# A change to a kernel

A Trainium2 kernel in Tile. Each change is traced through the code before it is run; then its result is given, and at the end why.

## The inputs

From the reference program:

~~~python
D_MODEL = 1024
BATCH = 1
SEQ = 256
DEPTH = 2
BLOCK_Q = 128
ROPE_THETA = 500000.0
ROPE_FRAC = 4
HA = 4
DA = 128
HB = 4
DB = 128
KV_LATENT = 256
HI = 8
DI = 64
TOPK_MAX = 256
HC = 4
DC = 64
DCV = 128
D_FF = 2816
CONV_W = 3
ALPHA = (2 * DEPTH) ** 0.25
BETA = (8 * DEPTH) ** -0.25
LN_EPS = 1e-5
RMS_EPS = 1e-6
IN_WIDTHS = (HA * DA, HA * DA, HA * DA, HA,
             HB * DB, KV_LATENT, HI * DI, DI, HI,
             HC * 2 * DC, HC * 2 * DC, HC * DCV)
D_IN = sum(IN_WIDTHS)
kernel_name = 'fox_dsa_diff_gated_hybrid'
_drawn_inputs = setup_inputs
def setup_inputs(seed: int = 0) -> dict:
    key = jax.random.key(seed)
    ks = jax.random.split(key, 26)
    f32 = jnp.float32
    def nrm(k, shape, fan_in, gain=1.0):
        return jax.random.normal(k, shape, f32) * (gain * fan_in ** -0.5)
    def gain_vec(k, shape):
        return 1.0 + 0.02 * jax.random.normal(k, shape, f32)
    def small(k, shape):
        return 0.02 * jax.random.normal(k, shape, f32)
    x = jax.random.normal(ks[0], (BATCH, SEQ, D_MODEL), f32)
    offs = jax.random.randint(ks[1], (BATCH, 1), 0, SEQ, dtype=jnp.int32)
    positions = offs + jnp.arange(SEQ, dtype=jnp.int32)[None, :]
    b_f = jnp.linspace(2.0, 6.0, HA, dtype=f32)[None, :] + 0.1 * jax.random.normal(ks[4], (DEPTH, HA), f32)
    return {
        'x': x,
        'positions': positions,
        'ln_in_g': gain_vec(ks[2], (D_MODEL,)),
        'ln_in_b': small(ks[3], (D_MODEL,)),
        'w_in': nrm(ks[5], (DEPTH, D_MODEL, D_IN), D_MODEL),
        'b_f': b_f,
        'kv_norm_g': gain_vec(ks[6], (DEPTH, KV_LATENT)),
        'w_ukv': nrm(ks[7], (DEPTH, KV_LATENT, 2 * DB), KV_LATENT),
        'lam_qk': 0.1 * jax.random.normal(ks[8], (DEPTH, 4, DC), f32),
        'diff_norm_g': gain_vec(ks[9], (DEPTH, DCV)),
        'w_gate': nrm(ks[10], (DEPTH, D_MODEL, 3 * D_MODEL), D_MODEL),
        'w_br_a': nrm(ks[11], (DEPTH, HA * DA, D_MODEL), HA * DA, BETA),
        'w_br_b': nrm(ks[12], (DEPTH, HB * DB, D_MODEL), HB * DB, BETA),
        'w_br_c': nrm(ks[13], (DEPTH, HC * DCV, D_MODEL), HC * DCV, BETA),
        'w_out': nrm(ks[14], (DEPTH, D_MODEL, D_MODEL), D_MODEL, BETA),
        'ln1_g': gain_vec(ks[15], (DEPTH, D_MODEL)),
        'ln1_b': small(ks[16], (DEPTH, D_MODEL)),
        'w_up': nrm(ks[17], (DEPTH, D_MODEL, 2 * D_FF), D_MODEL),
        'conv_w': nrm(ks[18], (DEPTH, CONV_W, D_FF), CONV_W),
        'conv_b': small(ks[19], (DEPTH, D_FF)),
        'w_down': nrm(ks[20], (DEPTH, D_FF, D_MODEL), D_FF, BETA),
        'ln2_g': gain_vec(ks[21], (DEPTH, D_MODEL)),
        'ln2_b': small(ks[22], (DEPTH, D_MODEL)),
    }
def setup_inputs(seed=0):
    import zlib
    import numpy as np
    out = dict(_drawn_inputs(seed))
    spreads = {}
    factors = {'kv_norm_g': 8.0, 'lam_qk': 8.0, 'diff_norm_g': 8.0, 'conv_b': 8.0}
    for name, (base, spread) in spreads.items():
        noise = np.random.default_rng([zlib.crc32(name.encode()), seed]).standard_normal(out[name].shape)
        drawn = base * np.exp(spread * noise) if base else spread * noise
        out[name] = __import__('jax').numpy.asarray(drawn.astype(out[name].dtype))
    for name, factor in factors.items():
        out[name] = (out[name] * factor).astype(out[name].dtype)
    return out
~~~

## The kernel

This version passes the check below. Parts that the changes do not touch are left out, as marked.

~~~python
import math
from contextlib import ExitStack
import numpy as np
import concourse.bass as bass
import concourse.tile as tile
from concourse import mybir
from concourse._compat import with_exitstack
F32 = mybir.dt.float32
R32 = mybir.dt.float32r
BF16 = mybir.dt.bfloat16
I32 = mybir.dt.int32
AF = mybir.ActivationFunctionType
ALU = mybir.AluOpType
AX = mybir.AxisListType
P = 128
D = 1024
KD = D // P
S = 256
DEPTH = 2
TOPK = 64
LATENT = 256
D_FF = 2816
NPAIR = D_FF // 256
NFT = D_FF // P
ALPHA = (2 * DEPTH) ** 0.25
LN_EPS = 1e-5
RMS_EPS = 1e-6
OFF = dict(aq=0, ak=512, av=1024, af=1536, bq=1540, bc=2052, biq=2308, bik=2820,
           biw=2884, cq=2892, ck=3404, cv=3916)
NG1 = 332
MASKED = -1.0e38
PICKED = -3.0e38
PICK_T = -2.0e38
C_ID, C_TRI, C_M01, C_INVF, C_COL, C_BM, C_W = 0, 128, 256, 512, 528, 534, 538
HL_BUFS = 16
RAW_BUFS = 4
# ... lines 37 to 39 left out
SM_BUFS = 28
# ... lines 41 to 59 left out
    def add(n, kts, cols=512, k0=0):
        step = 2 if cols <= 512 else 1
        for k in range(k0, k0 + kts, step):
            plan.append((n, k, step, cols))
# ... lines 64 to 86 left out
class Stream:
    def __init__(self, nc, ve, sc, clocks, flat, raw_pool, hl_pool, plan):
        self.nc, self.flat, self.raw_pool, self.hl_pool = nc, flat, raw_pool, hl_pool
        self.ve, self.sc, self.clocks = ve, sc, clocks
        self.hold = False
# ... lines 92 to 94 left out
        for (_, _, kts, cols) in plan:
            n = kts * cols
            c = len(self.chunks)
            self.chunks.append((off, n))
            off += P * n
# ... lines 100 to 104 left out
    def dma(self):
        if self.next_dma < len(self.chunks):
            c = self.next_dma
            off, n = self.chunks[c]
            t = self.raw_pool.tile([P, 1024], F32, name=f"raw{c}", tag="raw")
            src = bass.AP(tensor=self.flat.tensor, offset=off, ap=[[n, P], [1, n]])
            self.nc.sync.dma_start(t[:, :n], src)
            self.dma_clk = max(self.dma_clk, self.split_at.get(c - RAW_BUFS, 0)) + 1600
            self.clocks.done[t.name] = self.dma_clk + 2000
            self.raw[c] = t
            self.next_dma += 1
    def split(self, lo=None):
        i = self.next_split
        if i >= len(self.items):
            return
        c, q, w = self.items[i]
        t = self.hl_pool.tile([P, 2, 512], R32, name=f"hl{i}", tag="hl")
        r = self.raw[c][:, q:q + w]
        clk = self.clocks.clk
        clk["ACT"] = max(clk["ACT"], self.free_at.get(i - HL_BUFS, 0))
        self.sc.activation(t[:, 0, :w], r, AF.Copy)
        (lo or self.ve).tensor_tensor(t[:, 1, :w], r, t[:, 0, :w].bitcast(F32), ALU.subtract)
        self.hl[i] = t
        self.next_split += 1
        if i + 1 == len(self.items) or self.items[i + 1][0] != c:
            del self.raw[c]
            self.split_at[c] = clk["DVE"]
            self.dma()
    def take(self):
        t = self.hl[self.used]
        self.used += 1
        return t
    def free(self, n=1):
        for _ in range(n):
            del self.hl[self.freed]
            self.free_at[self.freed] = self.clocks.clk["PE"]
            self.freed += 1
        self.refill(2 * n)
    def refill(self, most, lo=None):
        while not self.hold and most > 0 and self.next_split < self.freed + HL_BUFS and self.next_split < len(self.items):
            self.split(lo)
            most -= 1
class Clocks:
    def __init__(self):
        self.clk = dict(PE=0.0, DVE=0.0, ACT=0.0, POOL=0.0)
        self.done = {}
# ... lines 151 to 166 left out
    def note(self, eng, op, args, kw):
        aps = [x for x in list(args) + list(kw.values()) if isinstance(x, bass.AP)]
        if not aps:
            return
        out = aps[0]
# ... lines 172 to 179 left out
    def now(self, eng):
        return max(self.clk[eng], self.clk["PE"])
class Engine:
    def __init__(self, real, key, clocks):
        self.real, self.key, self.clocks = real, key, clocks
    def __getattr__(self, op):
        f = getattr(self.real, op)
        def call(*args, **kw):
            f(*args, **kw)
            self.clocks.note(self.key, op, args, kw)
        return call
class Tasks:
    def __init__(self, clocks):
        self.live = []
        self.att = 0
        self.clocks = clocks
    def add(self, g):
        self.live.append(g)
    def tick(self, idle=0):
        self.clocks.clk["PE"] += idle
        for g in list(self.live):
            try:
                next(g)
            except StopIteration:
                self.live.remove(g)
    def until(self, cond):
        n = 0
        while not cond():
            self.tick(300)
            n += 1
            assert n < 2000
def par(*gens):
    gens = list(gens)
    while gens:
        for g in list(gens):
            try:
                next(g)
            except StopIteration:
                gens.remove(g)
        if gens:
            yield
@with_exitstack
def tile_hybrid(ctx: ExitStack, tc: tile.TileContext, a: dict, out: bass.AP):
    nc = tc.nc
    clocks = Clocks()
    ve, sc = Engine(nc.vector, "DVE", clocks), Engine(nc.scalar, "ACT", clocks)
    pe, gp = Engine(nc.tensor, "PE", clocks), Engine(nc.gpsimd, "POOL", clocks)
    cpool = ctx.enter_context(tc.tile_pool(name="cpool", bufs=1))
    rawp = ctx.enter_context(tc.tile_pool(name="rawp", bufs=RAW_BUFS))
    hlp = ctx.enter_context(tc.tile_pool(name="hlp", bufs=HL_BUFS))
    hp = ctx.enter_context(tc.tile_pool(name="hp", bufs=1))
    op = ctx.enter_context(tc.tile_pool(name="op", bufs=3))
    s4 = ctx.enter_context(tc.tile_pool(name="s4", bufs=S4_BUFS))
    s2 = ctx.enter_context(tc.tile_pool(name="s2", bufs=S2_BUFS))
    s1 = ctx.enter_context(tc.tile_pool(name="s1", bufs=S1_BUFS))
    ss = ctx.enter_context(tc.tile_pool(name="ss", bufs=SM_BUFS))
    accp = ctx.enter_context(tc.tile_pool(name="accp", bufs=4, space=bass.MemoryType.PSUM))
    attp = ctx.enter_context(tc.tile_pool(name="attp", bufs=4, space=bass.MemoryType.PSUM))
    ctx.enter_context(tc.manual_schedule())
    T = Tasks(clocks)
    plan, downs = stream_plan()
    W = Stream(nc, ve, sc, clocks, a["w"], rawp, hlp, plan * DEPTH)
    uid = [0]
    def nm(s):
        uid[0] += 1
        return f"{s}_{uid[0]}"
    def acc():
        return accp.tile([P, 512], F32, name=nm("acc"), tag="acc")
    def att():
        while T.att >= 4:
            yield
        T.att += 1
        return attp.tile([P, 512], F32, name=nm("att"), tag="att")
    def att_free():
        T.att -= 1
    def t4(shape, dt=F32, n="t4"):
        return s4.tile(shape, dt, name=nm(n), tag="s4")
    def t2(shape, dt=F32, n="t2"):
        return s2.tile(shape, dt, name=nm(n), tag="s2")
    def small(shape, n="sm"):
        return ss.tile(shape, F32, name=nm(n), tag="sm")
    def t1(shape, n, dt=F32):
        return s1.tile(shape, dt, name=nm(n), tag="s1")
    def bc_load(t, src, n, off=0):
        gp.dma_start(t, bass.AP(tensor=src.tensor, offset=off, ap=[[0, P], [1, n]]))
    def ready(eng, *aps, slack=0):
        while any(clocks.done.get(x.name, 0) > clocks.now(eng) + slack for x in aps):
            yield
    def mm(o, l, r, start, stop=True):
        pe.matmul(o, l, r, start=start, stop=stop, skip_group_check=True)
    def mm3(o, lh, ll, rh, rl, start, stop):
        mm(o, lh, rh, start, False)
        mm(o, ll, rh, False, False)
        mm(o, lh, rl, False, stop)
    h = [[hp.tile([P, 512], F32, name=f"h{t}{q}") for q in range(2)] for t in range(2)]
    cst = cpool.tile([P, C_W], F32, name="cst")
    posi = cpool.tile([P, 2], I32, name="posi")
    xv = a["x"].rearrange("o (t p) d -> p (o t) d", p=P)
    for t in range(2):
        for q in range(2):
            nc.sync.dma_start(h[t][q], xv[:, t, 512 * q:512 * q + 512])
    sc.dma_start(posi, a["positions"].rearrange("o (t p) -> p (o t)", p=P))
    sc.dma_start(cst, a["cst"])
    for _ in range(RAW_BUFS):
        W.dma()
    lng = hp.tile([P, D], F32, name="lng0", tag="lng")
    lnb = hp.tile([P, D], F32, name="lnb0", tag="lnb")
    bc_load(lng, a["ln_in_g"], D)
    bc_load(lnb, a["ln_in_b"], D)
    bf = cpool.tile([P, DEPTH, 4], F32, name="bf")
    kvg = cpool.tile([P, DEPTH, LATENT], F32, name="kvg")
    lamq = t2([P, DEPTH, 256], n="lamq")
    nlam = cpool.tile([P, DEPTH], F32, name="nlam")
    dg = cpool.tile([P, DEPTH, P], F32, name="dg")
    convp = cpool.tile([P, DEPTH, NFT, 4], F32, name="convp")
    bc_load(bf, a["b_f"], DEPTH * 4)
    bc_load(kvg, a["kv_norm_g"], DEPTH * LATENT)
    bc_load(lamq, a["lam_qk"], DEPTH * 256)
    bc_load(dg, a["diff_norm_g"], DEPTH * P)
    gp.dma_start(convp, a["convp"])
    ident = cst[:, C_ID:C_ID + P]
    tri = cst[:, C_TRI:C_TRI + P]
    negid = cpool.tile([P, P], BF16, name="negid")
    m01 = cpool.tile([P, 256], BF16, name="m01")
    m38 = cpool.tile([P, 256], F32, name="m38")
    ones = cpool.tile([P, P], F32, name="ones")
    half_pi = cpool.tile([P, 1], F32, name="half_pi")
    mhalf = cpool.tile([P, 8], F32, name="mhalf")
    ve.memset(ones, 1.0)
    ve.memset(half_pi, math.pi / 2)
    ve.memset(mhalf, -0.5)
    ve.tensor_scalar(negid, ident, MASKED, None, ALU.mult)
    ve.tensor_copy(m01, cst[:, C_M01:C_M01 + 256])
    ve.tensor_scalar(m38, cst[:, C_M01:C_M01 + 256], MASKED, None, ALU.mult)
    posf = cpool.tile([P, 2], F32, name="posf")
    ang = cpool.tile([P, 2, 16], F32, name="ang")
    rn = cpool.tile([P, 2, 16], F32, name="rn")
    cc16 = cpool.tile([P, 2, 32], F32, name="cc16")
    sn16 = cpool.tile([P, 2, 32], F32, name="sn16")
    cc8 = cpool.tile([P, 2, 16], F32, name="cc8")
    sn8 = cpool.tile([P, 2, 16], F32, name="sn8")
    rope_tab = {16: (cc8, sn8), 32: (cc16, sn16)}
    def rotary_tables():
        ve.tensor_copy(posf, posi)
        for t in range(2):
            ve.tensor_scalar(ang[:, t, :], cst[:, C_INVF:C_INVF + 16], posf[:, t:t + 1], None, ALU.mult)
        ve.tensor_scalar(rn, ang, 1.0 / (2 * math.pi), 12582912.0, ALU.mult, ALU.add)
        ve.tensor_scalar(rn, rn, 12582912.0, None, ALU.subtract)
        c1 = 6.28125
        c2 = float(np.float32(np.float32((2 * math.pi - c1) * 2 ** 20).astype(np.int64) / 2.0 ** 20))
        c3 = float(np.float32(2 * math.pi - c1 - c2))
        for c in (c1, c2, c3):
            ve.scalar_tensor_tensor(ang, rn, -c, ang, ALU.mult, ALU.add)
        ve.tensor_scalar(ang, ang, 3.1415925, -3.1415925, ALU.min, ALU.max)
        sc.activation(sn16[:, :, 16:32], ang, AF.Sin)
        ve.scalar_tensor_tensor(ang, ang, -1.0, ang, ALU.mult, ALU.min)
        sc.activation(cc16[:, :, 0:16], ang, AF.Sin, bias=half_pi)
        ve.tensor_scalar(sn16[:, :, 0:16], sn16[:, :, 16:32], -1.0, None, ALU.mult)
        ve.tensor_copy(cc16[:, :, 16:32], cc16[:, :, 0:16])
        for q in range(2):
            ve.tensor_copy(cc8[:, :, 8 * q:8 * q + 8], cc16[:, :, 0:16:2])
            ve.tensor_copy(sn8[:, :, 8 * q:8 * q + 8], sn16[:, :, 16 * q:16 * q + 16:2])
    def lambdas():
        for l in range(DEPTH):
            lam_init = 0.8 - 0.6 * math.exp(-0.3 * l)
            lpr = t1([P, 2, 64], "lpr")
            lsum = small([P, 2], "lsum")
            lq = lamq[:, l, :].rearrange("p (a b c) -> p a b c", a=2, b=2)
            ve.tensor_tensor(lpr, lq[:, :, 0, :], lq[:, :, 1, :], ALU.mult)
            ve.tensor_reduce(lsum, lpr, AX.X, ALU.add)
            sc.activation(lsum, lsum, AF.Exp)
            ve.scalar_tensor_tensor(nlam[:, l:l + 1], lsum[:, 1:2], lam_init, lsum[:, 0:1],
                                    ALU.subtract, ALU.subtract)
            ve.tensor_scalar(dg[:, l, :], dg[:, l, :], 1.0 - lam_init, None, ALU.mult)
    def new_hT():
        return (hp.tile([P, KD, S], R32, name=nm("hTh"), tag="hTh"),
                hp.tile([P, KD, S], R32, name=nm("hTl"), tag="hTl"))
    def ln_half(tb, q, st, bank=None):
        hs = h[tb][q]
        if bank is not None:
            ve.scalar_tensor_tensor(hs, hs, ALPHA, bank, ALU.mult, ALU.add)
        ve.bn_stats(st[:, q, :], hs)
    def ln_apply(tb, st, g, b):
        mv = small([P, 2], "mv")
        ve.bn_aggr(mv, st)
        ve.tensor_scalar(mv[:, 1:2], mv[:, 1:2], LN_EPS, None, ALU.add)
        rs = small([P, 1], "rs")
        gp.tensor_tensor(rs, mv[:, 1:2], mhalf[:, :1], ALU.pow)
        y = h[tb]
        for q in range(2):
            ve.scalar_tensor_tensor(y[q], y[q], mv[:, 0:1], g[:, 512 * q:512 * q + 512], ALU.subtract, ALU.mult)
        for q in range(2):
            ve.scalar_tensor_tensor(y[q], y[q], rs, b[:, 512 * q:512 * q + 512], ALU.mult, ALU.add)
    def transpose4(dst, src, n=4):
        for i in range(n):
            pe.transpose(dst[:, i * P:(i + 1) * P], src[:, i * P:(i + 1) * P], ident)
    def split_out(hi, lo, src):
        sc.activation(hi, src, AF.Copy)
        ve.tensor_tensor(lo, src, hi.bitcast(F32), ALU.subtract)
    def ln_tail(tb, st, hT, g, b, flag):
        ln_apply(tb, st, g, b)
        for q in range(2):
            yield from ready("PE", h[tb][q])
            bk = yield from att()
            transpose4(bk, h[tb][q])
            split_out(hT[0][:, 4 * q:4 * q + 4, tb * P:(tb + 1) * P],
                      hT[1][:, 4 * q:4 * q + 4, tb * P:(tb + 1) * P],
                      bk.rearrange("p (k t) -> p k t", k=4))
            att_free()
        flag.add(tb)
    def unit_x(lhs, kts, ncols):
        bk = [acc(), acc()]
        for k in range(kts):
            w = W.take()
            for tb in range(2):
                lh, ll = lhs(k, tb)
                mm3(bk[tb][:, :ncols], lh, ll, w[:, 0, :ncols], w[:, 1, :ncols], k == 0, k == kts - 1)
                T.tick()
            W.free()
        return bk
    def unit_x_tbfirst(lhs, kts, ncols, ready=None):
        bk = [acc(), acc()]
        ws = [W.take() for _ in range(kts)]
        for tb in range(2):
            if ready:
                T.until(lambda: tb in ready)
            for k in range(kts):
                lh, ll = lhs(k, tb)
                mm3(bk[tb][:, :ncols], lh, ll, ws[k][:, 0, :ncols], ws[k][:, 1, :ncols], k == 0, k == kts - 1)
                if tb == 1:
                    W.free()
                T.tick()
        return bk
    def unit_w(hT, bks):
        for k in range(KD):
            w = W.take()
            for i in range(4):
                o = bks[i // 2][:, (i % 2) * 256:(i % 2) * 256 + 256]
                l = w[:, :, i * P:(i + 1) * P]
                first = k == 0 and i % 2 == 0
                mm(o, l[:, 0, :], hT[0][:, k, :], first, False)
                mm(o, l[:, 1, :], hT[0][:, k, :], False, False)
                mm(o, l[:, 0, :], hT[1][:, k, :], False, k == KD - 1)
                if i % 2:
                    T.tick()
            W.free()
    def rope(s, H, rot):
        cc, sn = rope_tab[rot]
        hf = rot // 2
        x = s.rearrange("p t (h d) -> p t h d", h=H)
        u = t1([P, 2, H, rot], "ru")
        v = t1([P, 2, H, rot], "rv")
        def b(tab):
            return tab.unsqueeze(2).broadcast_to([P, 2, H, tab.shape[-1]])
        ve.tensor_tensor(u, x[:, :, :, 0:rot], b(cc), ALU.mult)
        ve.tensor_tensor(v[:, :, :, 0:hf], x[:, :, :, hf:rot], b(sn[:, :, 0:hf]), ALU.mult)
        ve.tensor_tensor(v[:, :, :, hf:rot], x[:, :, :, 0:hf], b(sn[:, :, hf:rot]), ALU.mult)
        ve.tensor_tensor(x[:, :, :, 0:rot], u, v, ALU.add)
    def layer(l, hT, hflag):
        F = {}
        wu = t2([P, 2, 256], n="wu")
        gp.dma_start(wu, a["w_ukv"][l])
        lhs = lambda k, tb: (hT[0][:, k, tb * P:(tb + 1) * P], hT[1][:, k, tb * P:(tb + 1) * P])
        def evac(bk, ncols=512):
            s = t4([P, 2, ncols])
            for tb in range(2):
                sc.activation(s[:, tb, :], bk[tb][:, :ncols], AF.Copy)
            return s
        def task_g1(g1):
            ssq = small([P, 2], "ssq")
            junk = t2([P, LATENT])
            for tb in range(2):
                sc.activation(junk, g1[:, tb, :LATENT], AF.Square, accum_out=ssq[:, tb:tb + 1])
            ve.tensor_scalar(ssq, ssq, 1.0 / LATENT, RMS_EPS, ALU.mult, ALU.add)
            rr = small([P, 2], "rr")
            gp.tensor_tensor(rr, ssq, mhalf[:, :2], ALU.pow)
            ki = g1[:, :, 256:320]
            rope(ki, 1, 16)
            kd = t2([P, 2, 2, 64])
            for q in range(2):
                ve.tensor_copy(kd[:, :, q, :], ki)
            biw = small([P, 2, 8], "biw")
            ve.tensor_scalar(biw, g1[:, :, 320:328], 8 ** -0.5, None, ALU.mult)
            F["biw"] = biw
            kvn = t2([P, 2, LATENT])
            for tb in range(2):
                ve.scalar_tensor_tensor(kvn[:, tb, :], g1[:, tb, :LATENT], rr[:, tb:tb + 1],
                                        kvg[:, l, :], ALU.mult, ALU.mult)
            z = small([P, 2, 4], "z")
            e = small([P, 2, 4], "e")
            u = small([P, 2, 4], "u")
            d = small([P, 2, 4], "d")
            lf = small([P, 2, 4], "lf")
            ve.tensor_tensor(z, g1[:, :, 328:332],
                             bf[:, l, :].unsqueeze(1).broadcast_to([P, 2, 4]), ALU.add)
            ve.scalar_tensor_tensor(e, z, -1.0, z, ALU.mult, ALU.min)
            sc.activation(e, e, AF.Exp)
            wul = t4([P, 2, 2, 256], R32)
            split_out(wul[:, 0], wul[:, 1], wu)
            yield from ready("DVE", e)
            ve.tensor_scalar(u, e, 1.0, None, ALU.add)
            ve.tensor_scalar(d, u, 1.0, None, ALU.subtract)
            ve.tensor_tensor(d, e, d, ALU.subtract)
            sc.activation(e, u, AF.Ln)
            ve.reciprocal(u, u)
            ve.tensor_tensor(d, d, u, ALU.mult)
            ve.tensor_tensor(e, e, d, ALU.add)
            ve.scalar_tensor_tensor(lf, z, 0.0, e, ALU.min, ALU.subtract)
            lf16 = small([P, 2, 16], "lf16")
            ve.tensor_copy(lf16.rearrange("p t (h j) -> p t h j", j=4),
                           lf.unsqueeze(3).broadcast_to([P, 2, 4, 4]))
            yield from ready("PE", kvn, kd, lf16)
            bk = yield from att()
            for k in range(2):
                for tb in range(2):
                    pe.transpose(bk[:, k * 256 + tb * P:k * 256 + tb * P + P], kvn[:, tb, k * P:(k + 1) * P], ident)
            bi = yield from att()
            for tb in range(2):
                pe.transpose(bi[:, tb * P:(tb + 1) * P], kd[:, tb].rearrange("p a b -> p (a b)"), ident)
            c16 = bi[0:16, 256:512]
            mm(c16[:, 0:P], lf16[:, 0, :], tri, False)
            mm(c16[:, P:256], lf16[:, 0, :], ones, False)
            mm(c16[:, P:256], lf16[:, 1, :], tri, False)
            yield from ready("ACT", bk, bi)
            kvT = t4([P, 2, 2, 256], R32)
# ... lines 505 to 515 left out
            augR = t4([16, 4, 256], R32, "augR")
            col = lambda i: cst[0:16, C_COL + i:C_COL + i + 1]
            ve.tensor_copy(chr_, c16)
            ve.tensor_copy(ch, chr_.bitcast(F32))
            ve.tensor_tensor(cl, c16, ch, ALU.subtract)
            att_free()
            ve.tensor_scalar(t_, ch, col(0), col(2), ALU.mult, ALU.add)
# ... lines 523 to 525 left out
            for q in range(4):
                ve.tensor_scalar(augR[:, q, :], ch, cst[0:16, C_BM + q:C_BM + q + 1], None, ALU.mult)
            F["aug"] = (augL, augR)
            yield from ready("PE", kvT, wul)
            bk = yield from att()
            for tb in range(2):
                for k in range(2):
                    ts = slice(tb * P, (tb + 1) * P)
                    mm3(bk[:, tb * 256:tb * 256 + 256], kvT[:, 0, k, ts], kvT[:, 1, k, ts],
                        wul[:, 0, k, :], wul[:, 1, k, :], tb == 0 and k == 0, True)
            yield from ready("ACT", bk)
            kv = t2([P, 2, 256])
# ... lines 538 to 540 left out
            vb = cpool.tile([P, 2, P], F32, name=nm("vb"), tag="vb")
# ... lines 542 to 545 left out
            for tb in range(2):
                pe.transpose(bk[:, tb * P:(tb + 1) * P], kv[:, tb, 0:P], ident)
            yield from ready("ACT", bk)
            kbT = cpool.tile([P, 256], F32, name=nm("kbT"), tag="kbT")
            sc.activation(kbT, bk[:, 0:256], AF.Copy)
            att_free()
            F["kbT"] = kbT
        def task_rope_T(s, H, rot, scale, key):
            yield from ready("DVE", s)
            rope(s, H, rot)
            yield from ready("PE", s)
            o = t4([P, 4, 256])
            def job(tb):
                bk = yield from att()
                transpose4(bk, s[:, tb, :])
                yield from ready("ACT", bk)
                sc.activation(o[:, :, tb * P:(tb + 1) * P], bk.rearrange("p (k t) -> p k t", k=4),
                              AF.Copy, scale=scale)
                att_free()
            yield from par(job(0), job(1))
            F[key] = o
        def need(*keys):
            while any(k not in F for k in keys):
                yield
            for k in keys:
                yield from ready("PE", *(F[k] if isinstance(F[k], tuple) else (F[k],)))
        def task_index():
# ... lines 573 to 578 left out
            def job(qb, hs):
                kw = P * (qb + 1)
                bk = yield from att()
                for n, i in enumerate(hs):
                    o = 64 * (i % 2)
                    mm(bk[:, n * kw:(n + 1) * kw], qiT[o:o + 64, i // 2, qb * P:(qb + 1) * P],
                       kiT[o:o + 64, 0:kw], n == 0)
                yield from ready("ACT", bk)
# ... lines 587 to 602 left out
            sb0 = cpool.tile([P, P], BF16, name=nm("sb0"), tag="sb0")
            sb1 = cpool.tile([P, 256], BF16, name=nm("sb1"), tag="sb1")
            ve.scalar_tensor_tensor(sb0, s0, PICK_T, m01[:, P:256], ALU.is_gt, ALU.add)
            ve.scalar_tensor_tensor(sb1, s1, PICK_T, m01, ALU.is_gt, ALU.add)
            F["sel"] = (sb0, sb1)
        def softmax4(emit, p0, p1, rinv, norm=True):
            def job(qb, ms):
                kw = P * (qb + 1)
# ... lines 611 to 629 left out
        def emit_causal(bk, qb, nmap):
            if qb == 0:
                mm(bk.rearrange("p (n k) -> p n k", n=4), negid,
                   m01[:, P:256].unsqueeze(1).broadcast_to([P, 4, P]), True)
            else:
                v = bk.rearrange("p (n k) -> p n k", n=2)
                mm(v[:, :, P:256], negid, m01[:, P:256].unsqueeze(1).broadcast_to([P, 2, P]), True)
        def transpose_p(p0, p1, q0, q1):
            def job(src, dst, eng):
                bk = yield from att()
                for m in range(4):
                    pe.transpose(bk[:, m * P:(m + 1) * P], src[:, m, :], ident)
                yield from ready("ACT" if eng == 0 else "DVE", bk)
                v = bk.rearrange("p (m t) -> p m t", m=4)
                if eng == 0:
                    sc.activation(dst, v, AF.Copy)
                else:
                    ve.tensor_copy(dst, v)
                att_free()
            yield from par(job(p0, q0[:, :, 0:P], 0), job(p1[:, :, 0:P], q0[:, :, P:256], 1),
                           job(p1[:, :, P:256], q1, 0))
        def pv(q0, q1, vals, key):
            oT = op.tile([P, 2, 4, 256], R32, name=nm("oT"), tag="oT")
            def job(m0):
                bk = yield from att()
                for n in range(2):
                    m = m0 + n
                    mm(bk[:, n * 256:n * 256 + 256], vals(0, m), q0[:, m, :], n == 0)
                    mm(bk[:, n * 256 + P:n * 256 + 256], vals(1, m), q1[:, m, :], False)
                yield from ready("ACT", bk)
                split_out(oT[:, 0, m0:m0 + 2, :], oT[:, 1, m0:m0 + 2, :],
                          bk.rearrange("p (n t) -> p n t", n=2))
                att_free()
            yield from par(job(0), job(2))
            F[key] = oT
        def task_B():
            yield from need("sel", "qbT", "kbT", "vb")
            qbT, kbT, vb, sel = F["qbT"], F["kbT"], F["vb"], F["sel"]
            def emit(bk, qb, ms):
                kw = P * (qb + 1)
                mm(bk.rearrange("p (n k) -> p n k", n=len(ms)), negid,
                   sel[qb].unsqueeze(1).broadcast_to([P, len(ms), kw]), True)
                for n, m in enumerate(ms):
                    mm(bk[:, n * kw:(n + 1) * kw], qbT[:, m, qb * P:(qb + 1) * P], kbT[:, 0:kw], False)
            yield from attend(emit, lambda kb, m: vb[:, kb, :], "oB")
        def attend(emit, vals, key):
            p0 = t2([P, 4, P], n="p0")
            p1 = t4([P, 4, 256], n="p1")
            rinv = small([P, 2, 4], "rinv")
            yield from softmax4(emit, p0, p1, rinv)
            yield from ready("PE", p0, p1)
            q0 = t4([P, 4, 256], n="q0")
            q1 = t2([P, 4, P], n="q1")
            yield from transpose_p(p0, p1, q0, q1)
            yield from ready("PE", q0, q1)
            yield from pv(q0, q1, vals, key)
        def task_A():
            yield from need("qaT", "kaT", "av", "aug")
            qaT, kaT, av = F["qaT"], F["kaT"], F["av"]
            augL, augR = F["aug"]
            def emit(bk, qb, ms):
                kw = P * (qb + 1)
                emit_causal(bk, qb, len(ms))
                mm(bk.rearrange("p (n k) -> p n k", n=len(ms)), augL[:, qb * P:(qb + 1) * P],
                   augR[:, ms[0]:ms[0] + len(ms), 0:kw], False)
                for n, m in enumerate(ms):
                    mm(bk[:, n * kw:(n + 1) * kw], qaT[:, m, qb * P:(qb + 1) * P], kaT[:, m, 0:kw], False)
            yield from attend(emit, lambda kb, m: av[:, kb, m * P:(m + 1) * P], "oA")
        def task_C():
            yield from need("qcT", "kcT", "cv")
# ... lines 700 to 702 left out
            for c in range(2):
                def emit(bk, qb, ms):
                    kw = P * (qb + 1)
                    emit_causal(bk, qb, len(ms))
                    for n, m in enumerate(ms):
                        mm(bk[:, n * kw:(n + 1) * kw],
                           qcT[64 * c:64 * c + 64, m, qb * P:(qb + 1) * P],
                           kcT[64 * c:64 * c + 64, m, 0:kw], False)
                p0 = a0 if c == 0 else t2([P, 4, P], n="p0")
                p1 = a1 if c == 0 else t4([P, 4, 256], n="p1")
                rinv = small([P, 2, 4], "rinv")
                yield from softmax4(emit, p0, p1, rinv, norm=c == 0)
            ve.tensor_scalar(rinv, rinv, nlam[:, l:l + 1], None, ALU.mult)
            for qb, (pp, aa) in enumerate(((p0, a0), (p1, a1))):
                for m in range(4):
# ... lines 718 to 724 left out
            oc = t4([P, 2, 512], n="oc")
            ssq = small([P, 2, 4], "css")
            rr = small([P, 2, 4], "crr")
            def job(qb):
                bk = yield from att()
                for m in range(4):
                    o = bk[:, m * P:(m + 1) * P]
                    mm(o, q0[:, m, qb * P:(qb + 1) * P], cv[:, 0, m * P:(m + 1) * P], m == 0)
                    if qb:
                        mm(o, q1[:, m, :], cv[:, 1, m * P:(m + 1) * P], False)
                yield from ready("ACT", bk)
                for m in range(4):
                    sc.activation(oc[:, qb, m * P:(m + 1) * P], bk[:, m * P:(m + 1) * P], AF.Square,
                                  accum_out=ssq[:, qb, m:m + 1])
                ve.tensor_scalar(ssq[:, qb, :], ssq[:, qb, :], 1.0 / P, RMS_EPS, ALU.mult, ALU.add)
                gp.tensor_tensor(rr[:, qb, :], ssq[:, qb, :], mhalf[:, :4], ALU.pow)
                yield from ready("DVE", rr)
                for m in range(4):
                    ve.scalar_tensor_tensor(oc[:, qb, m * P:(m + 1) * P], bk[:, m * P:(m + 1) * P],
                                            rr[:, qb, m:m + 1], dg[:, l, :], ALU.mult, ALU.mult)
                att_free()
            yield from par(job(0), job(1))
            yield from ready("PE", oc)
            oT = op.tile([P, 2, 4, 256], R32, name=nm("oT"), tag="oT")
            def job2(qb):
                bk = yield from att()
                transpose4(bk, oc[:, qb, :])
                yield from ready("ACT", bk)
                split_out(oT[:, 0, :, qb * P:(qb + 1) * P], oT[:, 1, :, qb * P:(qb + 1) * P],
                          bk.rearrange("p (n t) -> p n t", n=4))
                att_free()
            yield from par(job2(0), job2(1))
            F["oC"] = oT
        sc.preload_act_table_set("natural_log_exp_and_others")
        bk = unit_x_tbfirst(lhs, KD, 512, hflag)
        T.add(task_rope_T(evac(bk), 4, 32, 128 ** -0.5, "qbT"))
        bk = unit_x(lhs, KD, NG1)
# ... lines 762 to 771 left out
        F["cv"] = evac(unit_x(lhs, KD, 512))
        for key, scale in (("qaT", 128 ** -0.5), ("kaT", 1.0)):
            bks = [acc(), acc()]
            unit_w(hT, bks)
            t = t4([P, 4, 256])
            for i in range(2):
                sc.activation(t[:, 2 * i:2 * i + 2, :], bks[i].rearrange("p (n t) -> p n t", n=2),
                              AF.Copy, scale=scale)
            F[key] = t
        T.add(task_A())
        F["av"] = evac(unit_x(lhs, KD, 512))
        lng = hp.tile([P, D], F32, name=nm("lng"), tag="lng")
        lnb = hp.tile([P, D], F32, name=nm("lnb"), tag="lnb")
        bc_load(lng, a["ln1_g"], D, l * D)
        bc_load(lnb, a["ln1_b"], D, l * D)
        mrg = [None, None]
        def gate():
            bk = unit_x(lhs, KD, 512)
            g = t4([P, 2, 512], n="gs")
            for tb in range(2):
                sc.activation(g[:, tb, :], bk[tb], AF.Sigmoid)
            return g
        def branch(key):
            T.until(lambda: key in F)
            oT = F[key]
            return unit_x(lambda k, tb: (oT[:, 0, k, tb * P:(tb + 1) * P], oT[:, 1, k, tb * P:(tb + 1) * P]),
                          4, 512)
        for key in ("oB", "oA"):
            for nh in range(2):
# ... lines 801 to 806 left out
                else:
                    for tb in range(2):
                        ve.tensor_tensor(g[:, tb, :], g[:, tb, :], bk[tb], ALU.mult)
                    gp.tensor_tensor(mrg[nh], mrg[nh], g, ALU.add)
        gc = [gate(), gate()]
        mT = [None, None]
        def task_merge(nh, bk):
            m = mrg[nh]
            mT[nh] = op.tile([P, 2, 4, 256], R32, name=nm("mT"), tag="oT")
# ... lines 816 to 818 left out
            for tb in range(2):
                yield from ready("PE", m)
                b2 = yield from att()
                transpose4(b2, m[:, tb, :])
                yield from ready("ACT", b2)
                split_out(mT[nh][:, 0, :, tb * P:(tb + 1) * P], mT[nh][:, 1, :, tb * P:(tb + 1) * P],
                          b2.rearrange("p (n t) -> p n t", n=4))
                att_free()
            F[f"mT{nh}"] = 1
        for nh in range(2):
            bk = branch("oC")
            T.add(task_merge(nh, bk))
        ob = [[acc(), acc()], [acc(), acc()]]
        T.until(lambda: "mT0" in F)
        for nh in range(2):
            for k in range(4):
                w = W.take()
                for tb in range(2):
                    ts = slice(tb * P, (tb + 1) * P)
                    mm3(ob[nh][tb], mT[0][:, 0, k, ts], mT[0][:, 1, k, ts], w[:, 0, :], w[:, 1, :], k == 0, False)
                    T.tick()
                W.free()
        T.until(lambda: "mT1" in F)
        ws = [[W.take() for k in range(4)] for nh in range(2)]
        hT1, flag1 = new_hT(), set()
        for tb in range(2):
            ts = slice(tb * P, (tb + 1) * P)
            st = small([P, 2, 6], "bst")
            for nh in range(2):
                for k in range(4):
                    w = ws[nh][k]
                    mm3(ob[nh][tb], mT[1][:, 0, k, ts], mT[1][:, 1, k, ts], w[:, 0, :], w[:, 1, :], False, k == 3)
                    if tb:
                        W.free()
                    T.tick()
                ln_half(tb, nh, st, ob[nh][tb])
            T.add(ln_tail(tb, st, hT1, lng, lnb, flag1))
        acts = {}
        def get_att():
            g = att()
            while True:
                try:
                    next(g)
                except StopIteration as e:
                    return e.value
                T.tick()
        ws = [W.take() for _ in range(KD)]
        us = []
        for tb in range(2):
            T.until(lambda: tb in flag1)
            bk = acc()
            for k in range(KD):
                ts = slice(tb * P, (tb + 1) * P)
                mm3(bk, hT1[0][:, k, ts], hT1[1][:, k, ts], ws[k][:, 0, :], ws[k][:, 1, :], k == 0, k == KD - 1)
                if tb:
                    W.free()
                T.tick()
            u = t2([P, 512], n="up0")
            sc.activation(u, bk, AF.Copy)
            us.append(u)
        lng = hp.tile([P, D], F32, name=nm("lng"), tag="lng")
        lnb = hp.tile([P, D], F32, name=nm("lnb"), tag="lnb")
        bc_load(lng, a["ln2_g"], D, l * D)
        bc_load(lnb, a["ln2_b"], D, l * D)
        def task_act(j, G, V):
            yield from ready("ACT", G)
            c = t2([P, 2, 256], n="cv")
            cw = lambda f, i: convp[:, l, 2 * j + f, i:i + 1]
            for f in range(2):
                g = G[:, f * 256:f * 256 + 256]
                sc.activation(c[:, f, :], g, AF.Identity, bias=cw(f, 3), scale=cw(f, 2))
            for f in range(2):
                g = G[:, f * 256:f * 256 + 256]
# ... lines 892 to 900 left out
            sc.activation(t[:, 0], c, AF.Copy)
            ve.tensor_tensor(t[:, 1], c, t[:, 0].bitcast(F32), ALU.subtract)
            acts[j] = t
        def task_first():
            G = yield from att()
            V = yield from att()
            for tb in range(2):
                yield from ready("PE", us[tb])
                for i in range(4):
                    o = (G if i < 2 else V)[:, (i % 2) * 256 + tb * P:(i % 2) * 256 + tb * P + P]
                    pe.transpose(o, us[tb][:, i * P:(i + 1) * P], ident)
            yield from task_act(0, G, V)
        dacc = None
        for j in range(NPAIR):
            if j == 0:
                T.add(task_first())
                continue
            G, V = get_att(), get_att()
            unit_w(hT1, [G, V])
            T.add(task_act(j, G, V))
            if j in downs and downs[j] and dacc is None:
                dacc = [[acc(), acc()], [acc(), acc()]]
            last = j == NPAIR - 1
            for d in downs.get(j, []):
                if last and d >= NPAIR - 2:
                    continue
                T.until(lambda: d in acts)
                for f in range(2):
                    for nh in range(2):
                        w = W.take()
                        for tb in range(2):
                            ts = slice(tb * P, (tb + 1) * P)
                            mm3(dacc[nh][tb], acts[d][:, 0, f, ts], acts[d][:, 1, f, ts], w[:, 0, :], w[:, 1, :],
                                d == 0 and f == 0, False)
                            T.tick()
                        W.free()
        ws = {(d, f, nh): W.take() for d in (NPAIR - 2, NPAIR - 1) for f in range(2) for nh in range(2)}
        hT2, flag2 = new_hT(), set()
        for tb in range(2):
            ts = slice(tb * P, (tb + 1) * P)
            st = small([P, 2, 6], "bst")
            for nh in range(2):
                for d in (NPAIR - 2, NPAIR - 1):
                    T.until(lambda: d in acts)
                    for f in range(2):
                        w = ws[d, f, nh]
                        mm3(dacc[nh][tb], acts[d][:, 0, f, ts], acts[d][:, 1, f, ts], w[:, 0, :], w[:, 1, :],
                            False, d == NPAIR - 1 and f == 1)
                        if tb:
                            W.free()
                        T.tick()
                ln_half(tb, nh, st, dacc[nh][tb])
            if l < DEPTH - 1:
                T.add(ln_tail(tb, st, hT2, lng, lnb, flag2))
            else:
                ln_apply(tb, st, lng, lnb)
                for q in range(2):
                    (nc.sync, sc)[q].dma_start(out[0, tb * P:(tb + 1) * P, 512 * q:512 * q + 512],
                                               h[tb][q])
        return hT2, flag2
    hT, hflag = new_hT(), set()
    for tb in range(2):
        st = small([P, 2, 6], "bst")
        for q in range(2):
            ln_half(tb, q, st)
        T.add(ln_tail(tb, st, hT, lng, lnb, hflag))
        T.tick()
        W.refill(4, gp)
    T.until(lambda: len(hflag) == 2)
    W.refill(HL_BUFS)
    rotary_tables()
    lambdas()
    for l in range(DEPTH):
        hT, hflag = layer(l, hT, hflag)
        while T.live:
            if l < DEPTH - 1 and len(hflag) < 2:
                break
            T.tick()
def lay_out(inp):
    plan, _ = stream_plan()
    parts = []
    for l in range(DEPTH):
        w_in = inp["w_in"][l]
        mats = {n: w_in[:, OFF[n]:OFF[n] + 512] for n in ("biq", "bq", "cq", "ck", "cv", "aq", "ak", "av")}
        mats["g1"] = np.concatenate([w_in[:, OFF["bc"]:OFF["bc"] + 256], w_in[:, OFF["bik"]:OFF["bik"] + 64],
                                     w_in[:, OFF["biw"]:OFF["biw"] + 8], w_in[:, OFF["af"]:OFF["af"] + 4]], axis=1)
        for nh in range(2):
            for b, n in enumerate(("w_br_a", "w_br_b", "w_br_c")):
                mats[f"gate{b}{nh}"] = inp["w_gate"][l][:, b * D + nh * 512:b * D + nh * 512 + 512]
                mats[f"br{b}{nh}"] = inp[n][l][:, nh * 512:nh * 512 + 512]
            mats[f"out{nh}"] = inp["w_out"][l][:, nh * 512:nh * 512 + 512]
        for j in range(NPAIR):
            mats[f"up{j}"] = np.concatenate([inp["w_up"][l][:, 256 * j:256 * j + 256],
                                             inp["w_up"][l][:, D_FF + 256 * j:D_FF + 256 * j + 256]], axis=1)
# ... lines 995 to 999 left out
def kernel(**inputs):
# ... lines 1001 to 1004 left out
    arrays = {n: np.ascontiguousarray(inp[n]) for n in
              ("x", "positions", "ln_in_g", "ln_in_b", "b_f", "kv_norm_g", "lam_qk", "diff_norm_g",
               "ln1_g", "ln1_b", "ln2_g", "ln2_b")}
    arrays["w"] = lay_out(inp)
    arrays["w_ukv"] = np.ascontiguousarray(
        inp["w_ukv"].reshape(DEPTH, 2, P, 256).transpose(0, 2, 1, 3))
    conv = np.concatenate([inp["conv_w"], inp["conv_b"][:, None, :]], axis=1)
    arrays["convp"] = np.ascontiguousarray(conv.reshape(DEPTH, 4, NFT, P).transpose(3, 0, 2, 1))
    arrays["cst"] = const_array()
    nc = _bacc.Bacc("TRN2", target_bir_lowering=False, num_devices=1)
    aps = {n: nc.dram_tensor(f"in_{n}_dram", v.shape, mybir.dt.from_np(v.dtype), kind="ExternalInput").ap()
           for n, v in arrays.items()}
    out = nc.dram_tensor("out_0_dram", (1, S, D), F32, kind="ExternalOutput").ap()
# ... lines 1018 to 1022 left out
~~~

## The check

Each version is built for the chip and then run in the instruction-level simulator with its race detector on. The run must end, and the outputs must be finite and agree with the reference within bounds. A version can fail by a data race, a semaphore race, a deadlock, NaN or inf, wrong values, a read of memory that it has not written, or a refusal by the build. The simulator fills memory that was never written with NaN and refuses most reads of bytes that still belong to an earlier tile. Tile gives a tile its slot at its first write; tiles of one tag take their slots in the order in which the code first writes them, while other ready work may be reordered; a deadlock over slots is found when the kernel is built.

## Change 1, to the kernel above

~~~diff
--- before.py
+++ after.py
@@ -277,9 +277,9 @@
     xv = a["x"].rearrange("o (t p) d -> p (o t) d", p=P)
     for t in range(2):
         for q in range(2):
-            nc.sync.dma_start(h[t][q], xv[:, t, 512 * q:512 * q + 512])
+            (nc.sync, sc)[q].dma_start(h[t][q], xv[:, t, 512 * q:512 * q + 512])
+    sc.dma_start(cst, a["cst"])
     sc.dma_start(posi, a["positions"].rearrange("o (t p) -> p (o t)", p=P))
-    sc.dma_start(cst, a["cst"])
     for _ in range(RAW_BUFS):
         W.dma()
     lng = hp.tile([P, D], F32, name="lng0", tag="lng")
@@ -292,11 +292,12 @@
     nlam = cpool.tile([P, DEPTH], F32, name="nlam")
     dg = cpool.tile([P, DEPTH, P], F32, name="dg")
     convp = cpool.tile([P, DEPTH, NFT, 4], F32, name="convp")
-    bc_load(bf, a["b_f"], DEPTH * 4)
-    bc_load(kvg, a["kv_norm_g"], DEPTH * LATENT)
-    bc_load(lamq, a["lam_qk"], DEPTH * 256)
-    bc_load(dg, a["diff_norm_g"], DEPTH * P)
-    gp.dma_start(convp, a["convp"])
+    def small_loads():
+        bc_load(bf, a["b_f"], DEPTH * 4)
+        bc_load(kvg, a["kv_norm_g"], DEPTH * LATENT)
+        bc_load(lamq, a["lam_qk"], DEPTH * 256)
+        bc_load(dg, a["diff_norm_g"], DEPTH * P)
+        gp.dma_start(convp, a["convp"])
     ident = cst[:, C_ID:C_ID + P]
     tri = cst[:, C_TRI:C_TRI + P]
     negid = cpool.tile([P, P], BF16, name="negid")
@@ -308,9 +309,15 @@
     ve.memset(ones, 1.0)
     ve.memset(half_pi, math.pi / 2)
     ve.memset(mhalf, -0.5)
-    ve.tensor_scalar(negid, ident, MASKED, None, ALU.mult)
-    ve.tensor_copy(m01, cst[:, C_M01:C_M01 + 256])
-    ve.tensor_scalar(m38, cst[:, C_M01:C_M01 + 256], MASKED, None, ALU.mult)
+    wz = cpool.tile([P, 256], BF16, name="wz")
+    ve.memset(wz, 0.0)
+    wb = accp.tile([P, 512], F32, name="wb", tag="acc")
+    for i in range(24):
+        mm(wb[:, 0:256], wz[:, 0:P], wz, True)
+    def masks():
+        ve.tensor_scalar(negid, ident, MASKED, None, ALU.mult)
+        ve.tensor_copy(m01, cst[:, C_M01:C_M01 + 256])
+        ve.tensor_scalar(m38, cst[:, C_M01:C_M01 + 256], MASKED, None, ALU.mult)
     posf = cpool.tile([P, 2], F32, name="posf")
     ang = cpool.tile([P, 2, 16], F32, name="ang")
     rn = cpool.tile([P, 2, 16], F32, name="rn")
@@ -359,17 +366,25 @@
         if bank is not None:
             ve.scalar_tensor_tensor(hs, hs, ALPHA, bank, ALU.mult, ALU.add)
         ve.bn_stats(st[:, q, :], hs)
-    def ln_apply(tb, st, g, b):
+    def ln_apply(tb, st, g, b, on_dve=True):
         mv = small([P, 2], "mv")
         ve.bn_aggr(mv, st)
         ve.tensor_scalar(mv[:, 1:2], mv[:, 1:2], LN_EPS, None, ALU.add)
         rs = small([P, 1], "rs")
         gp.tensor_tensor(rs, mv[:, 1:2], mhalf[:, :1], ALU.pow)
-        y = h[tb]
+        if on_dve:
+            for q in range(2):
+                y, gq, bq = h[tb][q], g[:, 512 * q:512 * q + 512], b[:, 512 * q:512 * q + 512]
+                ve.scalar_tensor_tensor(y, y, mv[:, 0:1], gq, ALU.subtract, ALU.mult)
+                ve.scalar_tensor_tensor(y, y, rs, bq, ALU.mult, ALU.add)
+            return
+        nmr = small([P, 1], "nmr")
+        ve.scalar_tensor_tensor(nmr, mv[:, 0:1], -1.0, rs, ALU.mult, ALU.mult)
         for q in range(2):
-            ve.scalar_tensor_tensor(y[q], y[q], mv[:, 0:1], g[:, 512 * q:512 * q + 512], ALU.subtract, ALU.mult)
-        for q in range(2):
-            ve.scalar_tensor_tensor(y[q], y[q], rs, b[:, 512 * q:512 * q + 512], ALU.mult, ALU.add)
+            y, gq, bq = h[tb][q], g[:, 512 * q:512 * q + 512], b[:, 512 * q:512 * q + 512]
+            sc.activation(y, y, AF.Identity, bias=nmr, scale=rs)
+            gp.tensor_tensor(y, y, gq, ALU.mult)
+            gp.tensor_tensor(y, y, bq, ALU.add)
     def transpose4(dst, src, n=4):
         for i in range(n):
             pe.transpose(dst[:, i * P:(i + 1) * P], src[:, i * P:(i + 1) * P], ident)
@@ -840,6 +855,7 @@
                 W.free()
         T.until(lambda: "mT1" in F)
         ws = [[W.take() for k in range(4)] for nh in range(2)]
+        W.hold = True
         hT1, flag1 = new_hT(), set()
         for tb in range(2):
             ts = slice(tb * P, (tb + 1) * P)
@@ -853,6 +869,8 @@
                     T.tick()
                 ln_half(tb, nh, st, ob[nh][tb])
             T.add(ln_tail(tb, st, hT1, lng, lnb, flag1))
+        T.tick()
+        W.hold = False
         acts = {}
         def get_att():
             g = att()
@@ -935,6 +953,7 @@
                             T.tick()
                         W.free()
         ws = {(d, f, nh): W.take() for d in (NPAIR - 2, NPAIR - 1) for f in range(2) for nh in range(2)}
+        W.hold = True
         hT2, flag2 = new_hT(), set()
         for tb in range(2):
             ts = slice(tb * P, (tb + 1) * P)
@@ -953,10 +972,12 @@
             if l < DEPTH - 1:
                 T.add(ln_tail(tb, st, hT2, lng, lnb, flag2))
             else:
-                ln_apply(tb, st, lng, lnb)
+                ln_apply(tb, st, lng, lnb, tb == 1)
                 for q in range(2):
                     (nc.sync, sc)[q].dma_start(out[0, tb * P:(tb + 1) * P, 512 * q:512 * q + 512],
                                                h[tb][q])
+        T.tick()
+        W.hold = False
         return hT2, flag2
     hT, hflag = new_hT(), set()
     for tb in range(2):
@@ -965,9 +986,9 @@
             ln_half(tb, q, st)
         T.add(ln_tail(tb, st, hT, lng, lnb, hflag))
         T.tick()
-        W.refill(4, gp)
-    T.until(lambda: len(hflag) == 2)
-    W.refill(HL_BUFS)
+    W.refill(HL_BUFS, gp)
+    small_loads()
+    masks()
     rotary_tables()
     lambdas()
     for l in range(DEPTH):
~~~

### Trace

1. Hunks in order.
- a: the `h[t][1]` loads move to the ACT queue; `cst` is issued before `posi`.
- b: the loads of `bf`, `kvg`, `lamq` (tag s2), `dg`, `convp` move into `small_loads()`.
- c: new bf16 tile `wz`, PSUM tile `wb` (tag acc), 24 matmuls; `negid`, `m01`, `m38` move into `masks()`.
- d: `ln_apply` reordered per `q`; new ACT/GpSimd branch with `nmr` (tag sm).
- e, f: `W.hold` set around the out-projection tail, then one `T.tick()`.
- g, h: the same around the down-projection tail; the last layer's `tb == 0` takes the new branch.
- i: prologue drops `W.refill(4, gp)` and `T.until(len(hflag) == 2)`; one `W.refill(HL_BUFS, gp)`, then `small_loads()`, `masks()`.

2. Hunk a. The copies are plain fp32 with no cast, legal from ACT. Each `h[t][q]` is its own tile, first read by `ve.bn_stats` in `ln_half`, a read Tile guards with a wait on that DMA.

3. Hunks b, c and i, moved writes. `lamq` and `dg` are first read in `lambdas()`, called after `small_loads()`. `bf`, `kvg`, `convp`, `negid`, `m01`, `m38` are read only inside `layer`. `ident` and `tri` are views of `cst`, loaded earlier. `lamq` is the first s2 tile written, as before; the next s2 write is `wu` in `layer`.

4. Warm-up matmuls. Stationary `wz[:, 0:P]` is 128×128 bf16, moving `wz` is 128×256, output `wb[:, 0:256]` is 1 KiB of fp32 in one bank. `ve.memset(wz, 0.0)` covers both operands. Every matmul has start True and stop True, so each overwrites and no group stays open. `wb` is never read; its release follows the 24th matmul, and the first `acc()` pair needs only two of the other three slots. `wz` adds 512 bytes per partition; the SBUF total cannot be formed because `S4_BUFS`, `S2_BUFS`, `S1_BUFS` are left out.

5. Do the start flags of `wb` leave cleared bits that a start-less matmul relies on? The Trainium skill, "PSUM — Partial Sum Buffer", states that the first-matmul flag clears the written-bits of its own 2 KiB bank only. `wb` is an accp bank. The printed acc users open with `k == 0`, `first`, or `d == 0 and f == 0`, so they reset the bank themselves. The start-less `c16` matmuls write `bi`, an attp bank, behind two transposes into the same tile.

6. Hunk d, DVE branch: per half, `(y - mean) * g`, then `* rs + b`, the same arithmetic with the loops fused. New branch: `nmr = (mean * -1) * rs`; the activation gives `y * rs + nmr = (y - mean) * rs`; then `* gq`, `+ bq`. The formula is the same up to fp32 rounding. `bias` and `scale` are fp32 `[P, 1]` SBUF tiles, the form `task_act` uses with `cw`. The GpSimd operands `y`, `gq`, `bq` are all SBUF, all 128 partitions from partition 0, so each core rereads only its own partitions. The Trainium skill, "ScalarE: Activation LUTs", lists identity among the fillers present in every table set. The output DMA reads `h[0][q]` after the add, a tracked dependency. `mv`, `rs`, `nmr`, `st` are four sm tiles against `SM_BUFS = 28`.

7. Prologue without the `T.until`. After both ticks both `ln_apply` calls are traced, since `ln_tail` runs `ln_apply` before its first yield. The transposes and `split_out` into `hT` may be untraced. Can `layer(0)` read `hT` early? Its first reader is `unit_x_tbfirst(lhs, KD, 512, hflag)`, with `T.until(lambda: tb in ready)` before each block's matmuls, and `flag.add(tb)` follows both `split_out` calls. `if ready:` tests the set's truth, so an empty `hflag` skips the wait for `tb = 0`.

8. Is `hflag` empty at that point? `ln_tail(0)` gets two ticks in the prologue. Its gate is `ready("PE", h[tb][q])`, which yields while `clocks.done[h]` exceeds `clocks.now("PE")`, that is `clk["PE"]`. The ticks use `idle=0`. `clk["PE"]` is advanced only by the 24 warm-up matmuls. `done` of `h[0][0]` is set by the DVE chain: memsets, two `bn_stats` of 512, `bn_aggr`, a GpSimd pow, two 512-wide `scalar_tensor_tensor`; `h[0][1]` needs two more. The body of `note` and the cost model are left out, so these numbers cannot be computed. No printed line after the loop ticks: `W.refill`, `small_loads`, `masks`, `rotary_tables`, `lambdas` contain no `T.tick`. Unless the warm-up clock passes the DVE chain, `hflag` is `set()` on entry.

9. Following the empty case. `ws` takes 8 items out of 16 split. For `tb = 0`, `if ready:` is false, and `k = 0` traces `mm3(bk[0][:, :512], hT[0][:, 0, 0:128], hT[1][:, 0, 0:128], ...)` before the first `T.tick()` of that loop. If `ln_tail(0)` still waits at `q = 0`, no instruction has written `hTh` or `hTl`, and this matmul reads never-written SBUF. If `q = 0` is done and `q = 1` is not, `k = 0..3` are covered and `k = 4` reads `hT[:, 4, 0:128]` unwritten unless the ticks between release it first. Those ticks advance `clk["PE"]` by three matmuls each, so `k = 0` is the exposed read. A write traced later is ordered after the read, not before it.

10. The old code closed this for layer 0 with `T.until(lambda: len(hflag) == 2)`, the removed line. For layer 1 the main loop breaks on `len(hflag) < 2`; there `ln_tail(0)` is ticked 8 times during the `tb = 1` matmuls with `clk["PE"]` advancing, plus the new tick. With `W.hold` true fewer DVE splits precede it, so `flag2` fills no later than before.

11. How likely is the escape in step 8? 24 matmuls of 256 columns are about 2.5 to 5 µs of PE clock, after the `wz` memset. The chain to `h[0][1]` is about six 512-element fp32 DVE operations near 0.6 to 0.7 µs each plus small ones, about 4.5 to 5 µs, and more if input DMA latency is modelled. The escape needs both gates open within two ticks; it is possible but the smaller chance. With `h[0][0]` near 3.3 µs, a half-finished `ln_tail(0)` is also possible, rescued or not by the per-`k` ticks.

12. Hold, hunks e to h. Does `take()` run out? At the out tail 8 items are taken and freed with no refill. Entering with the window full (`next_split = freed + 16`), 8 split items remain, and `ws = [W.take() for _ in range(KD)]` takes exactly 8. Each later `free` refills 2, giving 16 after 8 frees. The down tail matches: 8 taken, 8 left, 8 taken by the next `unit_x_tbfirst`. At the stream's end all items are already split, so the count closes there too.

13. `W.refill(16, gp)`: the low-part subtract on GpSimd reads SBUF `raw` and writes SBUF `hl`; 16 items fill 16 slots, and each raw slot is released by its splits before `dma()` reuses it, so no slot cycle forms.

14. Weighing. Steps 2 to 6, 12 and 13 close. The open fault is the removed `T.until` together with `if ready:` on an empty set: the first q-projection matmul of layer 0 is likely traced before `split_out` writes `hT`. It is fixed at trace time, independent of the run's schedule, but rests on unseen clock costs. A read of a tile with no prior write could instead be refused at build. The forecast is a read of unwritten memory.

Verdict before the run: it reads memory that it has not written, or goes out of bounds (chance of passing: 30 in 100).

### Result

The version read memory that it had not written, or went out of bounds.

~~~text
RuntimeError: Attempt to read data for sbuf tensor hTh_2_163 (id: 38) accessed memory that's uninitialized
~~~

## Trying a fix

Steps 7 to 9 found this: `hTh_2` is the prologue's `hT`, its name the second `nm` call after `lamq`, read through the empty `hflag`. A repair can make `unit_x_tbfirst` wait on an empty set; testing for `None` does so for both layers, without restoring the prologue's wait.

~~~diff
--- before.py
+++ after.py
@@ -417,5 +417,5 @@
         ws = [W.take() for _ in range(kts)]
         for tb in range(2):
-            if ready:
+            if ready is not None:
                 T.until(lambda: tb in ready)
             for k in range(kts):
~~~

Each token block's matmuls are now traced only after both `split_out` calls of that block and its `flag.add(tb)`. `T.until` adds 300 to the PE clock per tick, so the gates open well within 2000 ticks. `take` counts stay unchanged, and the earlier build reached simulation. What remains is a second fault hidden behind the first read, such as in the last layer's ACT and GpSimd branch; steps 6 and 12 argue against one. Chance of passing: 90 in 100.

The patched version passed the check.

With `if ready is not None:` as its one edit, the patched version passed, which confirms the cause; it was not run on a chip. The patch cures the fault and keeps every hunk; only the overlap of the first block's matmuls with `ln_tail(0)` goes, and they needed that order. In "the second `nm` call after `lamq`", `lamq` is itself the first call, so `hTh` is the next one. No other printed guard needs mending.

## Why change 1 failed

The rule that decides the case comes from plain Python: an empty set is false. Before the change, `T.until(lambda: len(hflag) == 2)` protected `if ready:` in layer 0 by handing `layer` a full set. Tile orders a read only after writes traced earlier. A chip would be harmed too (not run): the matmul would multiply whatever bytes stood in the slot, and the `qbT` projection of the first 128 tokens would be wrong.

The trace in hindsight. Step 7 decided the case, and steps 9 and 10 hold with it on the unwritten read and the removed wait. Steps 8 and 11 rested on the left-out `note` costs, and step 11's timings were estimates. The runs settle that doubt: the patched version differs only where the set is empty, and it passed. They also settle step 14's doubt, since the build accepted the kernel. They do not say whether `k = 0` or `k = 4` was the read. Step 10's claim that `flag2` fills no later rested on the same unseen clocks; the patched version makes it moot.

To carry over. When a change removes a wait that filled a progress set before its consumer was traced, check how the consumer's own guard tests that set: a truth test such as `if ready:` skips the wait exactly when nothing is finished yet.
